# A change to a kernel

A Trainium2 kernel in Tile for eight cores. Each change is traced through the code before it is run; then its result is given, and at the end why.

## The inputs

From the reference program:

~~~python
D_MODEL = 1024
BATCH = 1
SEQ = 1024
DEPTH = 2
GRID_W = 64
ATTN_Q_HEADS = 8
ATTN_KV_HEADS = 2
ATTN_HEAD_DIM = 64
ATTN_WIDTH = ATTN_Q_HEADS * ATTN_HEAD_DIM
ATTN_KV_WIDTH = ATTN_KV_HEADS * ATTN_HEAD_DIM
Q_BLOCK = 128
RET_HEADS = 4
RET_HEAD_DIM = 128
RET_WIDTH = RET_HEADS * RET_HEAD_DIM
RET_CHUNK = 128
N_BRANCHES = 2
ROPE_THETA = 10000.0
EPS = 1e-6
IN_SPLITS = (ATTN_WIDTH, ATTN_KV_WIDTH, ATTN_KV_WIDTH, ATTN_WIDTH,
             RET_WIDTH, RET_WIDTH, RET_WIDTH, RET_WIDTH, N_BRANCHES * D_MODEL)
D_IN = sum(IN_SPLITS)
kernel_name = "hybrid_gqa_retention_gated_encoder"
_drawn_inputs = setup_float32
def setup_float32(seed: int = 0) -> dict:
    key = jax.random.key(0)
    ks = jax.random.split(key, 14)
    f32 = jnp.float32
    x = jax.random.normal(ks[0], (BATCH, SEQ, D_MODEL), f32)
    norm_g = 1.0 + 0.02 * jax.random.normal(ks[1], (DEPTH, D_MODEL), f32)
    w_in = jax.random.normal(ks[2], (DEPTH, D_MODEL, D_IN), f32) * D_MODEL ** -0.5
    attn_q_norm = 1.0 + 0.02 * jax.random.normal(ks[3], (DEPTH, ATTN_HEAD_DIM), f32)
    attn_k_norm = 1.0 + 0.02 * jax.random.normal(ks[4], (DEPTH, ATTN_HEAD_DIM), f32)
    base_logit = jnp.log(2.0 ** (5.0 + jnp.arange(RET_HEADS, dtype=f32)) - 1.0)
    ret_decay_fwd = base_logit[None] + 0.1 * jax.random.normal(ks[5], (DEPTH, RET_HEADS), f32)
    ret_decay_bwd = base_logit[None] + 0.1 * jax.random.normal(ks[6], (DEPTH, RET_HEADS), f32)
    ret_gn_w = 1.0 + 0.02 * jax.random.normal(ks[7], (DEPTH, RET_WIDTH), f32)
    w_branch_attn = jax.random.normal(ks[8], (DEPTH, ATTN_WIDTH, D_MODEL), f32) * ATTN_WIDTH ** -0.5
    w_branch_ret = jax.random.normal(ks[9], (DEPTH, RET_WIDTH, D_MODEL), f32) * RET_WIDTH ** -0.5
    w_out = jax.random.normal(ks[10], (DEPTH, D_MODEL, D_MODEL), f32) * D_MODEL ** -0.5
    final_norm_g = 1.0 + 0.02 * jax.random.normal(ks[11], (D_MODEL,), f32)
    return {"x": x, "norm_g": norm_g, "w_in": w_in, "attn_q_norm": attn_q_norm,
            "attn_k_norm": attn_k_norm, "ret_decay_fwd": ret_decay_fwd,
            "ret_decay_bwd": ret_decay_bwd, "ret_gn_w": ret_gn_w,
            "w_branch_attn": w_branch_attn, "w_branch_ret": w_branch_ret,
            "w_out": w_out, "final_norm_g": final_norm_g}
def setup_float32(seed=0):
    import zlib
    import numpy as np
    out = dict(_drawn_inputs(seed))
    spreads = {}
    factors = {'norm_g': 2.789,
     'attn_q_norm': 8.0,
     'attn_k_norm': 8.0,
     'ret_gn_w': 6.353,
     'final_norm_g': 2.831}
    for name, (base, spread) in spreads.items():
        noise = np.random.default_rng([zlib.crc32(name.encode()), seed]).standard_normal(out[name].shape)
        drawn = base * np.exp(spread * noise) if base else spread * noise
        out[name] = __import__('jax').numpy.asarray(drawn.astype(out[name].dtype))
    for name, factor in factors.items():
        out[name] = (out[name] * factor).astype(out[name].dtype)
    return out
def setup_inputs():
    return {k: jnp.asarray(v).astype(jnp.bfloat16) for k, v in setup_float32(0).items()}
~~~

## The kernel

This version passes the check below. Parts that the changes do not touch are left out, as marked.

~~~python
import numpy as np
from concourse import mybir, bass
from concourse.masks import make_identity
from concourse.libnrt import PhysicalAddress, get_dma_mask_from_physical, logical_to_physical_core_id
F32 = mybir.dt.float32
F16 = mybir.dt.float16
BF16 = mybir.dt.bfloat16
ALU = mybir.AluOpType
ACT = mybir.ActivationFunctionType
AX = mybir.AxisListType
P = 128
NR = 8
EPS = 1e-6
GROUP = [list(range(NR))]
QA, KA, VA, GA, QR, KR, VR, GR, GM = 0, 512, 640, 768, 1280, 1792, 2304, 2816, 3328
OFF_K, OFF_V, OFF_KR, OFF_VR, PAY = 0, 256, 388, 900, 1412
def input_shard_spec():
    return {"x": (None, ("core_a", "core_b"), None)}
def rope_tables():
# ... lines 20 to 22 left out
    for hd in (64, 128):
# ... lines 24 to 27 left out
        parts.append(np.stack([c, c], axis=2).reshape(1024, hd))
        parts.append(np.stack([-sn, sn], axis=2).reshape(1024, hd))
    return np.concatenate(parts, axis=1).astype(np.float16)
def kernel(tc, ins, outs):
    nc = tc.nc
    V, S, G, T = nc.vector, nc.scalar, nc.gpsimd, nc.tensor
    pid = nc.sync.partition_id()
    par = pid % 2
    rope_d = nc.inline_tensor(rope_tables(), name="rope_tab")
    rank_d = nc.inline_tensor((np.arange(NR, dtype=np.float32) * P).reshape(NR, 1), name="rank_tab")
    w_in, w_ba, w_br, w_o = ins["w_in"], ins["w_branch_attn"], ins["w_branch_ret"], ins["w_out"]
    dma_log = []
    def after(d, ins_):
# ... lines 41 to 50 stand in the diff
        return d
    with (
        tc.sbuf_pool(name="const", bufs=1) as cp,
        tc.sbuf_pool(name="wts", bufs=8) as wp,
        tc.sbuf_pool(name="work", bufs=1) as sp,
        tc.sbuf_pool(name="tmp", bufs=2) as tp,
        tc.psum_pool(name="psa", bufs=2) as pa,
        tc.psum_pool(name="psb", bufs=1) as pb,
        tc.psum_pool(name="psf", bufs=2) as pf,
        tc.psum_pool(name="pso", bufs=1) as po_,
        tc.manual_schedule(engines={mybir.EngineType.PE, mybir.EngineType.DVE, mybir.EngineType.Activation,
                                    mybir.EngineType.SP}),
    ):
        def t1k(shape, name):
            return tp.tile(shape, F16, name=name, tag="t1k", bufs=15)
        def t2k(shape, dt, name):
            return tp.tile(shape, dt, name=name, tag="t2k", bufs=3)
        rope = cp.tile([P, 2, 384], F16, name="rope")
        rk = cp.tile([P, 1], F32, name="rk")
        gn_rows = cp.tile([16, P], BF16, name="gn_rows")
        qkw = cp.tile([P, 2, 2, 64], BF16, name="qkw")
        dec = cp.tile([P, 2, 8], BF16, name="dec")
# ... lines 73 to 110 stand in the diff
            for nm, src in (("wba", w_ba[l]), ("wbr", w_br[l])):
                t = wp.tile([P, 2, 4, 512], BF16, name="wt", tag="w")
                v = src.rearrange("(k p) c -> p k c", p=P)
                for j, c in ((0, par * 512), (1, (1 - par) * 512)):
                    dd = ld(t[:, j], v[:, :, bass.ds(c, 512)])
                    if first:
                        after(dd, gate)
                    first = False
                d[nm] = t
            for j, c in ((0, par * 512), (1, (1 - par) * 512)):
                t = wp.tile([P, 4, 1024], BF16, name="wt", tag="w")
                for k2 in range(2):
# ... lines 123 to 128 stand in the diff
        ident = cp.tile([P, P], F16, name="ident")
        identb = cp.tile([16, 16], BF16, name="identb")
        mhalf = cp.tile([P, 8], F32, name="mhalf")
        kscale = cp.tile([P, 1], F32, name="kscale")
        wz = cp.tile([P, 512], F16, name="wz")
        V.memset(wz[:], 0.0)
        V.memset(mhalf[:], -0.5)
        V.memset(kscale[:], float(np.log(P ** -0.5)))
        iot = sp.tile([P, 8, P], F32, name="iot", tag="AT", bufs=2)
        G.iota(iot[:], pattern=[[-P, 8], [1, P]], base=0, channel_multiplier=-1, allow_small_or_imprecise_dtypes=True)
        make_identity(nc, ident32[:])
        pay = [cp.tile([P, PAY], F16, name=f"pay{l}") for l in range(2)]
        every = cp.tile([P, NR, PAY], F16, name="every")
        qT = cp.tile([65, 8, P], F16, name="qT")
        qrT = cp.tile([P, 4, P], F16, name="qrT")
        ug = cp.tile([P, 2, 512], F16, name="ug")
        tgR = cp.tile([P, 2, 512], F16, name="tgR")
        hTr = cp.tile([P, 8, P], F16, name="hTr")
        nmz = cp.tile([P, 8, 65], F16, name="nmz")
        G.memset(nmz[:], 0.0)
        for l in range(2):
            G.memset(pay[l][:, OFF_K:OFF_K + 256], 0.0)
            G.memset(pay[l][64:65, OFF_K:OFF_K + 256], 1.0)
            G.memset(pay[l][:, OFF_V:OFF_V + 132], 2.0)
        def keep_warm(n):
# ... lines 154 to 159 stand in the diff
        gT = cp.tile([P, 16], F32, name="gT")
        dpos = cp.tile([P, 8, P], F16, name="dpos")
        dneg = cp.tile([P, 8, P], F16, name="dneg")
        dm = cp.tile([P, 2, 4, 2, 2, P], F16, name="dm")
        atab = cp.tile([P, 2, 2, 2, 2, 64], F16, name="atab")
        x = cp.tile([P, 1024], F32, name="x")
        x16 = cp.tile([P, 1024], F16, name="x16")
        ssx = cp.tile([P, 2, 2], F32, name="ssx")
        def make_atab(l, t):
            sc = 0.125 if t == 0 else 1.0
            w_ = qkw[:, t, l, :]
            wv = w_.rearrange("p (a f j) -> p a f j", a=2, f=2)
            for m in range(2):
                V.scalar_tensor_tensor(atab[:, l, t, m, 0, :], rope[:, m, 0:64], sc, w_, ALU.mult, ALU.mult)
                sv = rope[:, m, 64:128].rearrange("p (a f j) -> p a f j", a=2, f=2)
# ... lines 175 to 180 stand in the diff
            eb = tp.tile([P, 8, P], F16, name="eb", bufs=2)
            S.activation(ef[:], dpos[:], ACT.Exp, scale=lg[:, i:i + 1], bias=kscale[:, 0:1])
            S.activation(eb[:], dneg[:], ACT.Exp, scale=nlg[:, 8 + i:9 + i], bias=kscale[:, 0:1])
            return h, ef, eb
        def mask_min(hm):
            h, ef, eb = hm
            s, hh = h // 2, h % 2
            for m in range(2):
                b = m ^ s
                V.tensor_tensor(dm[:, s, :, m, hh, :], ef[:, b::2, :], eb[:, b::2, :], ALU.min)
        def rstd_ms(ss, n, inv):
            ms = tp.tile([P, 8], F32, name="ms", bufs=4)
            r = tp.tile([P, 8], F32, name="rs", bufs=4)
            V.tensor_scalar(ms[:, 0:n], ss, inv, EPS, ALU.mult, ALU.add)
            with tc.high_priority():
                G.tensor_tensor(r[:, 0:n], ms[:, 0:n], mhalf[:, 0:n], ALU.pow)
            return r
        def rope_rot(dst, t, tabc, tabs, nh, hd):
            a = t1k([P, 512], "ra")
            b = t1k([P, 512], "rb")
# ... lines 201 to 204 left out
            V.tensor_tensor(av, tv, tabc.unsqueeze(1).to_broadcast([P, nh, hd]), ALU.mult)
# ... lines 206 to 208 left out
            for f in range(2):
                V.tensor_tensor(
                    b5[:, :, :, f, :], t5[:, :, :, 1 - f, :],
                    s4[:, :, f, :].unsqueeze(1).to_broadcast([P, nh, 2, q]), ALU.mult)
            V.tensor_tensor(dst, a[:, 0:n], b[:, 0:n], ALU.add)
        def sumsq(src, ss_col, eng):
            junk = t2k([P, 1024], F16, "junk")
            n = src.shape[-1]
            if eng == "act":
                S.activation(junk[:, 0:n], src, ACT.Square, accum_out=ss_col)
            else:
                V.tensor_tensor_reduce(junk[:, 0:n], src, src, 1.0, 0.0, ALU.mult, ALU.add, ss_col)
        def norm_pe(src, r):
            dg = tp.tile([P, P], F16, name="dg")
            V.tensor_scalar(dg[:], ident[:], r[:, 0:1], None, ALU.mult)
            pt = pa.tile([P, 8, P], F32, name="psa")
            for k in range(8):
# ... lines 226 to 236 stand in the diff
                r = lg_ % 8
                pd = logical_to_physical_core_id(lg_ - r + (r ^ 1), arm.node_id_4, trn_type="TRN2")
                yield r % 2, arm.pa, PhysicalAddress.from_phys(pd)
        def fused_pair(cc, sem, moves):
            for p_, me, peer in each_arm():
                ts = []
                for k, (dst, src0, src1) in enumerate(moves):
                    n = 8 // len(moves)
                    m0 = ((1 << n) - 1) << (k * n)
                    ts.append(bass.RemoteDMATransfer(
                        dma_engine_mask=m0, src=src0, dst=bass.Dst(dst(p_), rid=me.rid, pnc=me.pnc, write_sem=sem.sem)))
                    ts.append(bass.RemoteDMATransfer(
                        dma_engine_mask=m0 << 8, src=src1, dst=bass.Dst(dst(p_), rid=peer.rid, pnc=peer.pnc, write_sem=sem.sem)))
                cc.remote_dma_fused(ts)
        def to_peer(cc, sem, dst, src):
            for p_, me, peer in each_arm():
                cc.remote_dma(dst, src, remote_sem=sem, pid=peer.pnc, routing_id=peer.rid, dma_engine_mask=0xffff)
        dflat = dec[:].rearrange("p a b -> p (a b)")
        V.tensor_scalar(l1[:], dflat, -1.0, None, ALU.mult)
# ... lines 256 to 267 stand in the diff
            with tc.collective(replica_groups=GROUP, shared_outs=shared, sems=6) as cc:
                hTo = sp.tile([P, 8, P], F16, name="hTo")
                hTp = hTr
                if l == 0:
                    hTp = sp.tile([P, 8, P], F16, name="hTp", tag="goT")
                    ss0 = tp.tile([P, 8], F32, name="ss", bufs=4)
# ... lines 274 to 286 stand in the diff
                    make_atab(0, 1)
                    make_atab(0, 0)
                    V.tensor_scalar(dneg[:], iot[:], rk[:, 0:1], 0.0, ALU.add, ALU.min)
# ... lines 290 to 298 stand in the diff
                    to_peer(cc, cc.sems[4], hTr[:], hTo[:])
                    cc.wait_inc(cc.sems[4], 16, acquire=[hTr[:]])
                hTs = (hTo, hTp)
                def zmm(nm, m, c0, n, ps, ks=range(8)):
                    for k in ks:
                        T.matmul(ps, lhsT=hTs[m][:, k, :], rhs=w[nm][:, k, c0:c0 + n], start=(k == 0), stop=(k == 7))
                py = pay[l]
                qsT = sp.tile([64, 2, 4, P], F16, name="qsT")
                qsR = sp.tile([P, 2, 2, P], F16, name="qsR")
                ugs = sp.tile([P, 2, 512], F16, name="ugs", tag="mT")
                qro, qrr, kr_ = [None] * 2, [None] * 2, [None] * 2
                def sq_red(z, nh):
                    n = nh * 64
                    sq = t2k([P, 512], F32, "sq")
                    S.activation(sq[:, 0:n].rearrange("p (h d) -> p h d", h=nh), z, ACT.Square)
                    ss = tp.tile([P, 8], F32, name="ss", bufs=4)
                    return sq, ss
                def red_ms(sq, ss, nh):
                    V.tensor_reduce(ss[:, 0:nh], sq[:, 0:nh * 64].rearrange("p (h d) -> p h d", h=nh), AX.X, ALU.add)
                    return rstd_ms(ss[:, 0:nh], nh, 1.0 / 64)
                def q_copy(m, ps):
                    zq = t1k([P, 512], "zk")
                    S.copy(zq[:], ps[:, 0])
                    return zq
                def q_rope(m, zq):
                    qn = t1k([P, 256], "qn")
                    qrr[m] = t1k([P, 256], "krr")
                    rope_rot(qn[:], zq[:, 256:512], atab[:, l, 0, m, 0, :], atab[:, l, 0, m, 1, :], 4, 64)
                    rope_rot(qrr[m][:], zq[:, 0:256], rope[:, m, 128:256], rope[:, m, 256:384], 2, P)
                    return qn
                def q_scale(m, qn, rs):
                    qro[m] = t1k([P, 256], "qro")
                    V.tensor_tensor(
                        qro[m][:].rearrange("p (h d) -> p h d", h=4), qn[:].rearrange("p (h d) -> p h d", h=4),
                        rs[:, 0:4].unsqueeze(2).to_broadcast([P, 4, 64]), ALU.mult)
                def q_T(m):
                    pt = pb.tile([P, 6, P], F16, name="psb")
                    for h in range(4):
                        T.transpose(pt[0:64, 2 + h, :], qro[m][:, h * 64:(h + 1) * 64], ident[:])
                    for h in range(2):
                        T.transpose(pt[:, h, :], qrr[m][:, h * P:(h + 1) * P], ident[:])
                    V.tensor_copy(out=qsT[:, m], in_=pt[0:64, 2:6, :])
                    S.copy(qsR[:, m], pt[:, 0:2, :])
                def kr_copy(m, ps):
                    zr = t1k([P, 256], "zr")
                    S.copy(zr[:], ps[:, 0, 0:256])
                    S.copy(py[:, OFF_VR + m * 256:OFF_VR + (m + 1) * 256], ps[:, 0, 256:512])
                    kr_[m] = t1k([P, 256], "krr")
# ... lines 347 to 349 left out
                def kr_T():
                    pt = pb.tile([P, 2, 2, P], F16, name="psb")
                    for m in range(2):
                        for h in range(2):
                            T.transpose(pt[:, m, h, :], kr_[m][:, h * P:(h + 1) * P], ident[:])
                    return S.copy(py[:, OFF_KR:OFF_KR + 512].rearrange("p (m g q) -> p m g q", m=2, g=2), pt[:])
                def gg_out(m, ps):
                    th = t2k([P, 512], F32, "th")
                    S.activation(th[:], ps[:], ACT.Tanh, scale=0.5)
                    V.scalar_tensor_tensor(ugs[:, m], th[:], 1.0, ps[:], ALU.add, ALU.mult)
                def qslot():
                    return pa.tile([P, 2, 512], F32, name="psa")
                kps = pf.tile([P, 512], F32, name="psf")
                zk = t1k([P, 2, 128], "zk")
                def k_sq():
                    S.copy(zk[:], kps[:, 0:256].rearrange("p (m c) -> p m c", m=2))
                    r_ = sq_red(zk[:, :, 0:64], 2)
                    G.tensor_copy(out=py[:, OFF_V:OFF_V + 132].rearrange("p (m c) -> p m c", m=2)[:, :, 0:64], in_=zk[:, :, 64:128])
                    return r_
                def k_rope():
                    kn = t1k([P, 2, 64], "kn")
                    for m in range(2):
                        rope_rot(kn[:, m], zk[:, m, 0:64], atab[:, l, 1, m, 0, :], atab[:, l, 1, m, 1, :], 1, 64)
                    return kn
                zmm("kv", 0, 0, 128, kps[:, 0:128])
                if l == 0:
                    zmm("kv", 1, 0, 128, kps[:, 128:256])
                    sk = k_sq()
                    rsk = red_ms(*sk, 2)
                    kn = k_rope()
                q0 = qslot()
                zmm("q", 0, 0, 512, q0[:, 0])
                zq0 = q_copy(0, q0)
                sq0 = sq_red(zq0[:, 256:512].rearrange("p (h d) -> p h d", h=4), 4)
                if l == 1:
# ... lines 385 to 393 stand in the diff
                    rq0 = red_ms(*sq0, 4)
                    qn0 = q_rope(0, zq0)
                q1 = qslot()
                zmm("q", 1, 0, 512, q1[:, 0], range(0, 4) if l == 0 else range(8))
                def k_send():
# ... lines 399 to 405 stand in the diff
                if l == 0:
                    inca = k_send()
                    zmm("q", 1, 0, 512, q1[:, 0], range(4, 8))
# ... lines 409 to 414 stand in the diff
                    inca = k_send()
                rq1 = red_ms(*sq1, 4)
                q_T(0)
                qn1 = q_rope(1, zq1)
                zmm("kr", 0, 0, 512, r0_[:, 0], range(4, 8))
                zr0 = kr_copy(0, r0_)
                q_scale(1, qn1, rq1)
                r1_ = qslot()
                zmm("kr", 1, 0, 512, r1_[:, 0], range(0, 5))
                q_T(1)
                kr_rope(0, zr0)
                zmm("kr", 1, 0, 512, r1_[:, 0], range(5, 8))
                with tc.high_priority():
                    fused_pair(cc, cc.sems[1], [
# ... lines 429 to 439 stand in the diff
                cc.wait_inc(cc.sems[0], inca, acquire=[every[:, :, 0:OFF_KR]])
                cc.wait_inc(cc.sems[1], 16, acquire=[qT[:], qrT[:]])
                cc.wait_inc(cc.sems[5], incb, acquire=[every[:, :, OFF_KR:PAY]])
                load_late(l, w, gate)
                if l == 0:
                    wl = load_layer(1)
                ev = every
                goT = sp.tile([P, 8, P], F16, name="goT", tag="goT")
                goa = sp.tile([P, 512], F16, name="goa")
                tgL = sp.tile([P, 2, 512], F16, name="tgL", tag="tgL")
                tgs = sp.tile([P, 2, 512], F16, name="tgs", tag="tgs")
                def qk1(g, h):
                    ps = pa.tile([P, 2, 512], F32, name="psa")
                    for j in range(2):
                        T.matmul(ps[:, j], lhsT=qT[0:64, g * 4 + h, :],
                                 rhs=ev[0:64, g + 4 * j:g + 4 * j + 3:2, OFF_K:OFF_K + 256], start=True, stop=True)
                    V.tensor_reduce(nmz[:, g * 4 + h, 64:65], ps[:], AX.XY, ALU.max, negate=True)
                def nm_T(g):
                    pt = pb.tile([P, 4, P], F16, name="psb")
                    for h in range(4):
                        T.transpose(pt[0:65, h, :], nmz[:, g * 4 + h, :], ident[:])
                    V.tensor_copy(out=qT[64:65, g * 4:g * 4 + 4, :], in_=pt[64:65])
                PT = [None, None]
                def qk2(g, bs):
                    if PT[g] is None:
                        PT[g] = sp.tile([P, 4, 2, 4, P], F16, name="PT", tag="PT", bufs=2)
                    for b in bs:
                        j, m = b // 2, b % 2
                        ps = pf.tile([P, 512], F32, name="psf")
                        o = OFF_K + m * P
                        T.matmul(ps[:], lhsT=ev[0:65, 2 * j + g, o:o + P],
                                 rhs=qT[0:65, g * 4:g * 4 + 4, :], start=True, stop=True)
                        S.activation(PT[g][:, j, m].rearrange("p h q -> p (h q)"), ps[:], ACT.Exp)
                def av(g):
                    poa = po_.tile([P, 4, 65], F32, name="pso")
                    for h in range(4):
                        for j in range(4):
                            for m in range(2):
                                o = OFF_V + m * 66
                                T.matmul(poa[:, h, :], lhsT=PT[g][:, j, m, h, :], rhs=ev[:, 2 * j + g, o:o + 65],
                                         start=(j == 0 and m == 0), stop=(j == 3 and m == 1))
                    return poa
                def av_out(g, poa):
                    rec = tp.tile([P, 4, 1], F32, name="rec")
                    V.reciprocal(rec[:], poa[:, :, 64:65])
                    oa = t1k([P, 4, 64], "oa")
                    V.tensor_tensor(oa[:], poa[:, :, 0:64], rec[:].to_broadcast([P, 4, 64]), ALU.mult)
                    V.tensor_tensor(goa[:, g * 256:(g + 1) * 256], oa[:].rearrange("p h d -> p (h d)"),
                                    ug[:, g, 0:256], ALU.mult)
                def goa_T(g):
                    pt = pb.tile([P, 2, P], F16, name="psb")
                    for k in range(2):
                        T.transpose(pt[:, k, :], goa[:, g * 256 + k * P:g * 256 + (k + 1) * P], ident[:])
                    S.copy(goT[:, g * 2:g * 2 + 2, :], pt[:])
                ATs = [None, None]
                def ret_s(s, jj):
                    if ATs[s] is None:
                        ATs[s] = sp.tile([P, 4, 2, 2, P], F16, name="AT", tag="AT", bufs=2)
                    pr = pa.tile([P, 2, 2, 2, P], F32, name="psa")
                    for j2 in range(2):
                        j = jj * 2 + j2
                        for m in range(2):
                            for hh in range(2):
                                o = OFF_KR + (m * 2 + hh) * P
                                T.matmul(pr[:, j2, m, hh, :], lhsT=ev[:, 2 * j + s, o:o + P], rhs=qrT[:, s * 2 + hh, :],
                                         start=True, stop=True)
                    return pr
                def ret_m(s, jj, pr):
                    V.tensor_tensor(ATs[s][:, jj * 2:jj * 2 + 2], pr[:], dm[:, s, jj * 2:jj * 2 + 2], ALU.mult)
                def ret_av(s, por):
                    for hh in range(2):
                        for j in range(4):
                            for m in range(2):
                                o = OFF_VR + m * 256 + hh * P
                                T.matmul(por[:, s * 2 + hh, :], lhsT=ATs[s][:, j, m, hh, :], rhs=ev[:, 2 * j + s, o:o + P],
                                         start=(j == 0 and m == 0), stop=(j == 3 and m == 1))
                def gm_out(m, b, ps):
                    S.activation((tgL, tgs)[m][:, b], ps[:], ACT.Tanh, scale=0.5)
                qk1(0, 0)
                qk1(0, 1)
# ... lines 520 to 526 stand in the diff
                gg_out(1, g1_)
                fused_pair(cc, cc.sems[2], [(lambda p_: ug[:, p_, :], ugs[:, 0], ugs[:, 1])])
                cc.wait_inc(cc.sems[2], 16, acquire=[ug[:]])
                qk1(0, 3)
                mk.append(mask_exp(l, 2))
                mask_min(mk[1])
# ... lines 533 to 538 stand in the diff
                zmm("gm1", 1, 0, 512, ps[:], range(0, 2))
                qk2(0, (0, 1))
                qk1(1, 1)
                zmm("gm1", 1, 0, 512, ps[:], range(2, 4))
                qk2(0, (2, 3))
                qk1(1, 2)
                zmm("gm1", 1, 0, 512, ps[:], range(4, 6))
                qk2(0, (4, 5))
                qk1(1, 3)
                zmm("gm1", 1, 0, 512, ps[:], range(6, 8))
                qk2(0, (6, 7))
# ... lines 550 to 556 stand in the diff
                ret_m(0, 0, pr00)
                qk2(1, (0, 1))
                poa0 = av(0)
                pr01 = ret_s(0, 1)
                av_out(0, poa0)
                ret_m(0, 1, pr01)
                qk2(1, (2, 3))
                pr10 = ret_s(1, 0)
                mask_min(mk[3])
                ret_m(1, 0, pr10)
                qk2(1, (4, 5))
                goa_T(0)
                por = po_.tile([P, 4, P], F32, name="pso")
                ret_av(0, por)
# ... lines 571 to 587 stand in the diff
                    V.bn_stats(bst[:, h, :], orr[:, h, :])
# ... lines 589 to 671 stand in the diff
~~~

## The check

Each version is built for the chip and then run in the instruction-level simulator with its race detector on. The run must end, and the outputs must be finite and agree with the reference within bounds. A version can fail by a data race, a semaphore race, a deadlock, NaN or inf, wrong values, a read of memory that it has not written, or a refusal by the build. The simulator fills memory that was never written with NaN and refuses most reads of bytes that still belong to an earlier tile. Tile gives a tile its slot at its first write; tiles of one tag take their slots in the order in which the code first writes them, while other ready work may be reordered; a deadlock over slots is found when the kernel is built.

## Change 1, to the kernel above

~~~diff
--- before.py
+++ after.py
@@ -41,10 +41,10 @@
         tc.add_manual_dep(d.ins, ins_.ins.name,
                           mybir.DependencyInfo(mybir.DependencyClass.Sync, mybir.DependencyReason.DATA),
                           reason="load after exchange")
-    def ld(out, in_):
+    def ld(out, in_, depth=2):
         d = nc.sync.dma_start(out=out, in_=in_)
-        if len(dma_log) >= 2:
-            tc.add_manual_dep(d.ins, dma_log[-2].ins.name,
+        if len(dma_log) >= depth:
+            tc.add_manual_dep(d.ins, dma_log[-depth].ins.name,
                               mybir.DependencyInfo(mybir.DependencyClass.Sync, mybir.DependencyReason.DATA),
                               reason="bounded loads in flight")
         dma_log.append(d)
@@ -73,38 +73,36 @@
         gnw = cp.tile([P, 2, 512], BF16, name="gnw")
         fng = cp.tile([P, 1024], BF16, name="fng")
         xb = [sp.tile([P, 1024], BF16, name=f"xb{m}", tag=("tgL", "tgs")[m]) for m in range(2)]
-        nc.sync.dma_start(out=rk[:], in_=rank_d[bass.ds(pid, 1), :].to_broadcast([P, 1]))
         nc.sync.dma_start(out=xb[0][:], in_=ins["x"][0, bass.ds(par * P, P), :])
         nc.sync.dma_start(out=xb[1][:], in_=ins["x"][0, bass.ds((1 - par) * P, P), :])
         nc.scalar.dma_start(out=dec[:, 0, :], in_=ins["ret_decay_fwd"].rearrange("l h -> (l h)").partition_broadcast(P))
         nc.scalar.dma_start(out=dec[:, 1, :], in_=ins["ret_decay_bwd"].rearrange("l h -> (l h)").partition_broadcast(P))
+        nc.sync.dma_start(out=rk[:], in_=rank_d[bass.ds(pid, 1), :].to_broadcast([P, 1]))
         nc.scalar.dma_start(out=gn_rows[:], in_=ins["norm_g"].rearrange("l (k p) -> (l k) p", p=P))
-        def wload(src, cols, tag="w"):
+        def wload(src, cols, tag="w", depth=2):
             width = sum(n for _, n in cols)
             t = wp.tile([P, 8, width], BF16, name="wt", tag=tag, bufs=2 if tag == "wkv" else 8)
             v = src.rearrange("(k p) c -> p k c", p=P)
             o = 0
             for c, n in cols:
-                ld(t[:, :, o:o + n], v[:, :, bass.ds(c, n)])
+                ld(t[:, :, o:o + n], v[:, :, bass.ds(c, n)], depth)
                 o += n
             return t
         def load_layer(l):
             d = {}
             wi = w_in[l]
             d["kv"] = wload(wi, [(KA + par * 64, 64), (VA + par * 64, 64)], "wkv")
+            d["q"] = wload(wi, [(QR + par * 256, 256), (QA + par * 256, 256)])
             if l == 0:
                 nc.sync.dma_start(out=qkw[:, 0], in_=ins["attn_q_norm"].rearrange("l d -> (l d)").partition_broadcast(P))
                 nc.sync.dma_start(out=qkw[:, 1], in_=ins["attn_k_norm"].rearrange("l d -> (l d)").partition_broadcast(P))
                 nc.sync.dma_start(out=rope[:, 0], in_=rope_d[bass.ds(pid * P, P), :])
                 nc.sync.dma_start(out=rope[:, 1], in_=rope_d[bass.ds((pid // 2) * 256 + (1 - par) * P, P), :])
-            d["q"] = wload(wi, [(QR + par * 256, 256), (QA + par * 256, 256)])
             d["kr"] = wload(wi, [(KR + par * 256, 256), (VR + par * 256, 256)])
             d["gg"] = wload(wi, [(GA + par * 256, 256), (GR + par * 256, 256)])
-            if l == 0:
-                nc.sync.dma_start(out=gnw[:], in_=ins["ret_gn_w"].rearrange("l d -> (l d)").partition_broadcast(P))
             for b in range(2):
                 c0 = GM + b * 1024 + par * 512
-                d[f"gm{b}"] = wload(wi, [(c0, 256), (c0 + 256, 256)])
+                d[f"gm{b}"] = wload(wi, [(c0, 256), (c0 + 256, 256)], depth=2 - (l == 0))
             return d
         def load_late(l, d, gate):
             first = True
@@ -123,6 +121,7 @@
                     ld(t[:, k2 * 2:k2 * 2 + 2], w_o[l][bass.ds(c + k2 * 256, 256), :].rearrange("(k p) c -> p k c", p=P))
                 d[f"wo{j}"] = t
             if l == 0:
+                nc.sync.dma_start(out=gnw[:], in_=ins["ret_gn_w"].rearrange("l d -> (l d)").partition_broadcast(P))
                 nc.sync.dma_start(out=fng[:], in_=ins["final_norm_g"][:].partition_broadcast(P))
         wl = load_layer(0)
         ident32 = cp.tile([P, P], F32, name="ident32")
@@ -154,6 +153,7 @@
             ps = po_.tile([P, 512], F32, name="pso")
             for _ in range(n):
                 T.matmul(ps[:], lhsT=wz[:, 0:P], rhs=wz[:], start=True, stop=True)
+        junk1 = cp.tile([P, 1], F32, name="junk1")
         lg = cp.tile([P, 16], F32, name="lg")
         l1 = cp.tile([P, 16], F32, name="l1")
         nlg = cp.tile([P, 16], F32, name="nlg")
@@ -175,6 +175,12 @@
                 ov = atab[:, l, t, m, 1, :].rearrange("p (a f j) -> p a f j", a=2, f=2)
                 for f in range(2):
                     V.scalar_tensor_tensor(ov[:, :, f, :], sv[:, :, f, :], sc, wv[:, :, 1 - f, :], ALU.mult, ALU.mult)
+        def rstd_x(l):
+            ms = tp.tile([P, 8], F32, name="ms", bufs=4)
+            r = tp.tile([P, 8], F32, name="rs", bufs=4)
+            V.scalar_tensor_tensor(ms[:, 0:1], ssx[:, l, 1:2], 1.0 / 1024, ssx[:, l, 0:1], ALU.mult, ALU.add)
+            G.tensor_tensor(r[:, 0:1], ms[:, 0:1], mhalf[:, 0:1], ALU.pow)
+            return r
         def mask_exp(l, h):
             i = l * 4 + h
             ef = tp.tile([P, 8, P], F16, name="ef", bufs=2)
@@ -226,11 +232,9 @@
                 T.matmul(pt[:, k, :], lhsT=src[:, k * P:(k + 1) * P], rhs=dg[:], start=True, stop=True)
             return pt
         def norm_out(pt, l, dst):
-            for a, b in ((0, 2), (2, 5)):
+            for a, b in ((0, 2), (2, 5), (5, 8)):
                 V.tensor_tensor(dst[:, a:b], pt[:, a:b],
                                 gT[:, l * 8 + a:l * 8 + b].unsqueeze(2).to_broadcast([P, b - a, P]), ALU.mult)
-            for k in range(5, 8):
-                S.activation(dst[:, k], pt[:, k], ACT.Copy, scale=gT[:, l * 8 + k:l * 8 + k + 1])
         def each_arm():
             for arm in tc.SwitchCoreId([mybir.EngineType.Pool], n=256):
                 lg_ = arm.logical
@@ -256,12 +260,13 @@
         V.tensor_tensor(l1[:], l1[:], dflat, ALU.min)
         S.activation(l1[:], l1[:], ACT.Exp)
         S.activation(l1[:], l1[:], ACT.Ln, bias=1.0)
+        S.activation(junk1[:], kscale[:], ACT.Exp)
         V.tensor_copy(out=ident[:], in_=ident32[:])
         V.tensor_copy(out=identb[:], in_=ident32[0:16, 0:16])
         V.tensor_scalar(dpos[:], iot[:], rk[:, 0:1], 0.0, ALU.add, ALU.max)
         gps = pb.tile([P, 16], BF16, name="psb")
+        keep_warm(14)
         T.transpose(gps[:], gn_rows[:], identb[:])
-        keep_warm(14)
         for l in range(2):
             w = wl
             shared = [every[:], qT[:], qrT[:], ug[:], tgR[:], hTr[:]]
@@ -274,13 +279,13 @@
                     ss1 = tp.tile([P, 8], F32, name="ss", bufs=4)
                     sumsq(xb[0][:], ss0[:, 0:1], "dve")
                     r0 = rstd_ms(ss0[:, 0:1], 1, 1.0 / 1024)
-                    sumsq(xb[1][:], ss1[:, 0:1], "act")
+                    sumsq(xb[1][:], ss1[:, 0:1], "dve")
                     V.tensor_scalar(lg[:], dflat, 0.0, None, ALU.min)
                     V.tensor_tensor(lg[:], lg[:], l1[:], ALU.subtract)
                     V.tensor_scalar(nlg[:], lg[:], -1.0, None, ALU.mult)
                     V.tensor_copy(out=gT[:], in_=gps[:])
+                    r1 = rstd_ms(ss1[:, 0:1], 1, 1.0 / 1024)
                     pt0 = norm_pe(xb[0], r0)
-                    r1 = rstd_ms(ss1[:, 0:1], 1, 1.0 / 1024)
                     norm_out(pt0, l, hTo)
                     pt1 = norm_pe(xb[1], r1)
                     norm_out(pt1, l, hTp)
@@ -290,9 +295,7 @@
                     G.tensor_copy(out=x[:], in_=xb[0][:])
                 else:
                     keep_warm(10)
-                    ss = tp.tile([P, 8], F32, name="ss", bufs=4)
-                    V.tensor_tensor(ss[:, 0:1], ssx[:, 0, 0:1], ssx[:, 0, 1:2], ALU.add)
-                    r = rstd_ms(ss[:, 0:1], 1, 1.0 / 1024)
+                    r = rstd_x(0)
                     pt = norm_pe(x16, r)
                     keep_warm(4)
                     norm_out(pt, l, hTo)
@@ -385,9 +388,9 @@
                     zmm("kv", 1, 0, 128, kps[:, 128:256])
                     sk = k_sq()
                     rq0 = red_ms(*sq0, 4)
-                    qn0 = q_rope(0, zq0)
                     rsk = red_ms(*sk, 2)
                     kn = k_rope()
+                    qn0 = q_rope(0, zq0)
                 kro = t1k([P, 2, 64], "kro")
                 V.tensor_tensor(kro[:], kn[:], rsk[:, 0:2].unsqueeze(2).to_broadcast([P, 2, 64]), ALU.mult)
                 if l == 0:
@@ -399,7 +402,7 @@
                     pt = pb.tile([P, 4, P], F16, name="psb")
                     for m in range(2):
                         T.transpose(pt[0:64, m, :], kro[:, m], ident[:])
-                    V.tensor_copy(out=py[0:64, OFF_K:OFF_K + 256].rearrange("p (m c) -> p m c", m=2), in_=pt[0:64, 0:2, :])
+                    S.copy(py[0:64, OFF_K:OFF_K + 256].rearrange("p (m c) -> p m c", m=2), pt[0:64, 0:2, :])
                     with tc.high_priority():
                         return cc.remote_dma_broadcast_einops(every[:, :, 0:OFF_KR], py[:, 0:OFF_KR], remote_sem=cc.sems[0],
                                                               repeat="R p f -> S p R f")
@@ -409,6 +412,7 @@
                 q_scale(0, qn0, rq0)
                 zq1 = q_copy(1, q1)
                 sq1 = sq_red(zq1[:, 256:512].rearrange("p (h d) -> p h d", h=4), 4)
+                mk = [mask_exp(l, 0)]
                 r0_ = qslot()
                 zmm("kr", 0, 0, 512, r0_[:, 0], range(0, 4))
                 if l == 1:
@@ -429,11 +433,11 @@
                         (lambda p_: qT[0:64, p_ * 4:p_ * 4 + 4, :], qsT[:, 0], qsT[:, 1]),
                         (lambda p_: qrT[:, p_ * 2:p_ * 2 + 2, :], qsR[:, 0], qsR[:, 1])])
                 zr1 = kr_copy(1, r1_)
-                mk = [mask_exp(l, 0)]
                 kr_rope(1, zr1)
                 g0_ = pf.tile([P, 512], F32, name="psf")
                 zmm("gg", 0, 0, 512, g0_[:])
                 gate = kr_T()
+                mk.append(mask_exp(l, 1))
                 with tc.high_priority():
                     incb = cc.remote_dma_broadcast_einops(every[:, :, OFF_KR:PAY], py[:, OFF_KR:PAY], remote_sem=cc.sems[5],
                                                           repeat="R p f -> S p R f")
@@ -520,7 +524,6 @@
                 gg_out(0, g0_)
                 g1_ = pf.tile([P, 512], F32, name="psf")
                 zmm("gg", 1, 0, 512, g1_[:], range(0, 4))
-                mk.append(mask_exp(l, 1))
                 qk1(0, 2)
                 zmm("gg", 1, 0, 512, g1_[:], range(4, 8))
                 mask_min(mk[0])
@@ -533,6 +536,7 @@
                 ps = po_.tile([P, 512], F32, name="pso")
                 zmm("gm0", 1, 0, 512, ps[:])
                 gm_out(1, 0, ps)
+                mk.append(mask_exp(l, 3))
                 nm_T(0)
                 qk1(1, 0)
                 ps = po_.tile([P, 512], F32, name="pso")
@@ -550,7 +554,6 @@
                 gm_out(1, 1, ps)
                 to_peer(cc, cc.sems[3], tgR[:], tgs[:])
                 cc.wait_inc(cc.sems[3], 16, acquire=[tgR[:]])
-                mk.append(mask_exp(l, 3))
                 mask_min(mk[2])
                 pr00 = ret_s(0, 0)
                 nm_T(1)
@@ -571,17 +574,19 @@
                 pr11 = ret_s(1, 1)
                 ret_m(1, 1, pr11)
                 qk2(1, (6, 7))
-                ps = pf.tile([P, 512], F32, name="psf")
-                zmm("gm0", 0, 0, 512, ps[:])
-                gm_out(0, 0, ps)
+                ugw = sp.tile([P, 4, P], F16, name="ugw")
+                if l == 0:
+                    V.tensor_scalar(gnw[:], gnw[:], 0.5, None, ALU.mult)
+                G.tensor_tensor(ugw[:].rearrange("p (s h) c -> p s (h c)", s=2), ug[:, :, 256:512],
+                                gnw[:, l, :].rearrange("p (s c) -> p s c", s=2), ALU.mult)
+                gmp = pf.tile([P, 512], F32, name="psf")
+                zmm("gm0", 0, 0, 512, gmp[:], range(0, 3))
                 ret_av(1, por)
+                zmm("gm0", 0, 0, 512, gmp[:], range(3, 8))
                 orr = t2k([P, 4, P], F32, "orr")
                 S.copy(orr[:], por[:])
-                ugw = sp.tile([P, 2, 256], F16, name="ugw")
-                if l == 0:
-                    V.tensor_scalar(gnw[:], gnw[:], 0.5, None, ALU.mult)
-                G.tensor_tensor(ugw[:], ug[:, :, 256:512], gnw[:, l, :].rearrange("p (s c) -> p s c", s=2), ALU.mult)
-                gor = sp.tile([P, 512], F16, name="gor")
+                gm_out(0, 0, gmp)
+                gor = sp.tile([P, 4, P], F16, name="gor")
                 bst = tp.tile([P, 4, 6], F32, name="bst")
                 mv = tp.tile([P, 4, 2], F32, name="mv")
                 for h in range(4):
@@ -589,83 +594,95 @@
                 for h in range(4):
                     V.bn_aggr(mv[:, h, :], bst[:, h, :])
                 rr = rstd_ms(mv[:, :, 1], 4, 1.0)
-                ps = pf.tile([P, 512], F32, name="psf")
-                zmm("gm1", 0, 0, 512, ps[:], range(0, 4))
+                yr = t1k([P, 4, P], "yr")
+                for h in range(4):
+                    V.scalar_tensor_tensor(yr[:, h, :], orr[:, h, :], mv[:, h, 0:1], ugw[:, h, :], ALU.subtract, ALU.mult)
                 poa1 = av(1)
-                zmm("gm1", 0, 0, 512, ps[:], range(4, 8))
-                gm_out(0, 1, ps)
                 av_out(1, poa1)
                 goa_T(1)
-                yr = t1k([P, 512], "yr")
-                for h in range(4):
-                    V.tensor_scalar(yr[:, h * P:(h + 1) * P], orr[:, h, :], mv[:, h, 0:1], rr[:, h:h + 1], ALU.subtract, ALU.mult)
-                V.tensor_tensor(gor[:], yr[:], ugw[:].rearrange("p s c -> p (s c)"), ALU.mult)
-                if l == 0:
-                    make_atab(1, 1)
-                    make_atab(1, 0)
-                pss = [pa.tile([P, 2, 512], F32, name="psa") for c in range(2)]
+                V.tensor_tensor(gor[:], yr[:], rr[:, 0:4].unsqueeze(2).to_broadcast([P, 4, P]), ALU.mult)
+                pa_t = [pf.tile([P, 512], F32, name="psf") for c in range(2)]
+                pr_t = [pa.tile([P, 512], F32, name="psa") for c in range(2)]
                 def branch(nm, c):
                     i = 0 if nm == "wba" else 1
                     for k in range(4):
-                        T.matmul(pss[c][:, i], lhsT=goT[:, 4 * i + k, :], rhs=w[nm][:, c, k, :], start=(k == 0), stop=(k == 3))
+                        T.matmul((pa_t, pr_t)[i][c][:], lhsT=goT[:, 4 * i + k, :], rhs=w[nm][:, c, k, :],
+                                 start=(k == 0), stop=(k == 3))
+                gmq = po_.tile([P, 512], F32, name="pso")
+                zmm("gm1", 0, 0, 512, gmq[:], range(0, 2))
+                branch("wba", 1)
                 branch("wba", 0)
-                branch("wba", 1)
+                tg = (tgL, tgR)
+                m0 = [t1k([P, 512], "m0") for c in range(2)]
+                m1 = [t1k([P, 512], "m1") for c in range(2)]
+                mm = [t1k([P, 512], "mm") for c in range(2)]
                 pt = pb.tile([P, 4, P], F16, name="psb")
                 for k in range(4):
-                    T.transpose(pt[:, k, :], gor[:, k * P:(k + 1) * P], ident[:])
+                    T.transpose(pt[:, k, :], gor[:, k, :], ident[:])
                 S.copy(goT[:, 4:8, :], pt[:])
+                for c in (1, 0):
+                    V.scalar_tensor_tensor(m0[c][:], tg[c][:, 0], 1.0, pa_t[c][:], ALU.add, ALU.mult)
+                zmm("gm1", 0, 0, 512, gmq[:], range(2, 6))
+                branch("wbr", 1)
                 branch("wbr", 0)
-                branch("wbr", 1)
+                zmm("gm1", 0, 0, 512, gmq[:], range(6, 8))
+                gm_out(0, 1, gmq)
                 mT = sp.tile([P, 8, P], F16, name="mT", tag="mT")
                 po = [pf.tile([P, 512], F32, name="psf") for c in range(2)]
-                tg = (tgL, tgR)
-                m0 = [t1k([P, 512], "m0") for c in range(2)]
-                for c in range(2):
-                    V.scalar_tensor_tensor(m0[c][:], tg[c][:, 0], 1.0, pss[c][:, 0], ALU.add, ALU.mult)
-                for c in range(2):
-                    m1 = t1k([P, 512], "m1")
-                    mm = t1k([P, 512], "mm")
-                    V.scalar_tensor_tensor(m1[:], tg[c][:, 1], 1.0, pss[c][:, 1], ALU.add, ALU.mult)
-                    V.tensor_tensor(mm[:], m0[c][:], m1[:], ALU.add)
+                for c in (1, 0):
+                    V.scalar_tensor_tensor(m1[c][:], tg[c][:, 1], 1.0, pr_t[c][:], ALU.add, ALU.mult)
+                    V.tensor_tensor(mm[c][:], m0[c][:], m1[c][:], ALU.add)
                     pt = pb.tile([P, 4, P], F16, name="psb")
                     for k in range(4):
-                        T.transpose(pt[:, k, :], mm[:, k * P:(k + 1) * P], ident[:])
+                        T.transpose(pt[:, k, :], mm[c][:, k * P:(k + 1) * P], ident[:])
                     S.copy(mT[:, c * 4:c * 4 + 4, :], pt[:])
                     for o in range(2):
                         cs = slice(o * 512, o * 512 + 512)
                         for k in range(4):
                             T.matmul(po[o][:], lhsT=mT[:, c * 4 + k, :], rhs=w[f"wo{c}"][:, k, cs],
-                                     start=(c == 0 and k == 0), stop=(c == 1 and k == 3))
+                                     start=(c == 1 and k == 0), stop=(c == 0 and k == 3))
+                if l == 0:
+                    make_atab(1, 1)
+                    make_atab(1, 0)
                 for c in range(2):
                     cs = slice(c * 512, c * 512 + 512)
                     V.scalar_tensor_tensor(x[:, cs], po[c][:], 0.5, x[:, cs], ALU.mult, ALU.add)
                     sumsq(x[:, cs], ssx[:, l, c:c + 1], "act")
-                    if l == 0:
+                V.tensor_scalar(ssx[:, l, 0:1], ssx[:, l, 0:1], 1.0 / 1024, EPS, ALU.mult, ALU.add)
+                if l == 0:
+                    for c in range(2):
+                        cs = slice(c * 512, c * 512 + 512)
                         V.tensor_copy(out=x16[:, cs], in_=x[:, cs])
         ysend = sp.tile([P, 1024], BF16, name="ysend", tag="tgL")
         xf = sp.tile([P, 1024], F32, name="xf", tag="AT", bufs=2)
         G.tensor_tensor(xf[:, 0:512], x[:, 0:512], fng[:, 0:512], ALU.mult)
         V.tensor_tensor(xf[:, 512:1024], x[:, 512:1024], fng[:, 512:1024], ALU.mult)
-        ss = tp.tile([P, 8], F32, name="ss", bufs=4)
-        V.tensor_tensor(ss[:, 0:1], ssx[:, 1, 0:1], ssx[:, 1, 1:2], ALU.add)
-        r = rstd_ms(ss[:, 0:1], 1, 1.0 / 1024)
+        r = rstd_x(1)
         V.tensor_scalar(ysend[:, 0:512], xf[:, 0:512], r[:, 0:1], None, ALU.mult)
         S.activation(ysend[:, 512:1024], xf[:, 512:1024], ACT.Copy, scale=r[:, 0:1])
-        yev = [wp.tile([P, NR, 512], BF16, name=f"yev{c}", tag="w") for c in range(2)]
-        with tc.collective(replica_groups=GROUP, shared_outs=[yev[0][:], yev[1][:]], sems=2) as cc:
+        yn = wp.tile([P, 3, 1024], BF16, name="yn", tag="w")
+        yf = [wp.tile([P, 4, 512], BF16, name=f"yf{c}", tag="w") for c in range(2)]
+        with tc.collective(replica_groups=GROUP, shared_outs=[yn[:], yf[0][:], yf[1][:]], sems=3) as cc:
             for arm in tc.SwitchCoreId([mybir.EngineType.Pool], n=256):
                 rank = arm.logical % 8
                 phys = [logical_to_physical_core_id(arm.logical - rank + k, arm.node_id_4, trn_type="TRN2") for k in range(8)]
                 root = PhysicalAddress.from_phys(phys[0])
                 masks = [get_dma_mask_from_physical(p, phys[0]) for p in phys]
-                for c in range(2):
-                    cs = slice(c * 512, c * 512 + 512)
-                    cc.remote_dma(yev[c][:, rank, :], ysend[:, cs], remote_sem=cc.sems[c], pid=root.pnc, routing_id=root.rid,
-                                  dma_engine_mask=masks[rank])
-                if rank == 0:
+                to_root = dict(pid=root.pnc, routing_id=root.rid, dma_engine_mask=masks[rank])
+                if 1 <= rank < 4:
+                    cc.remote_dma(yn[:, rank - 1, :], ysend[:], remote_sem=cc.sems[0], **to_root)
+                elif rank >= 4:
                     for c in range(2):
-                        cc.wait_inc(cc.sems[c], sum(bin(k).count("1") for k in masks), acquire=[yev[c][:]])
+                        cc.remote_dma(yf[c][:, rank - 4, :], ysend[:, c * 512:c * 512 + 512], remote_sem=cc.sems[1 + c], **to_root)
+                else:
+                    cnt = [bin(k).count("1") for k in masks]
+                    cc.wait_entry_barrier(synchronizes=[yn[:], yf[0][:], yf[1][:]])
+                    cc.wait_inc(cc.sems[0], sum(cnt[1:4]), acquire=[yn[:]])
+                    cc.wait_inc(cc.sems[1], sum(cnt[4:]), acquire=[yf[0][:]])
+                    cc.wait_inc(cc.sems[2], sum(cnt[4:]), acquire=[yf[1][:]])
+        ov = outs[0][0].rearrange("(r p) c -> p r c", p=P)
         with tc.If(pid < 1):
+            nc.sync.dma_start(out=ov[:, 0, :], in_=ysend[:])
+            nc.sync.dma_start(out=ov[:, 1:4, :], in_=yn[:])
             for c in range(2):
-                cs = slice(c * 512, c * 512 + 512)
-                nc.sync.dma_start(out=outs[0][0].rearrange("(r p) c -> p r c", p=P)[:, :, cs], in_=yev[c][:])
+                nc.sync.dma_start(out=ov[:, 4:8, c * 512:c * 512 + 512], in_=yf[c][:])
~~~

### Trace

1. Hunks, in order.
- `ld` gains `depth`; it changes DMA dependencies only.
- Loads: `rk` moves behind `xb`; `qkw`/`rope` move behind `q`; `gnw` moves into `load_late`; layer 0's `gm` loads use depth 1.
- `junk1` [P,1] with an extra `ACT.Exp`; `keep_warm(14)` precedes the `gps` transpose.
- `rstd_x` uses `ssx`, tags `ms` and `rs`.
- `norm_out` is entirely on DVE; `sumsq(xb[1])` moves to DVE; `r1` is earlier.
- `q_rope(0)` follows `k_rope`; `py` K copy goes from DVE to ACT.
- `mask_exp` 0, 1 and 3 move earlier (tags `ef`, `eb`, bufs 2).
- Tail: `ugw` [P,4,P], `gmp` (psf), `gmq` (pso), `pa_t` (psf), `pr_t` (psa), `yr` and `gor` reformulated, c order reversed, `make_atab(1, ...)` later.
- Final gather: `yn`, `yf`, three semaphores, entry barrier, direct store of `ysend`.

2. Loads. Can SP block before `gnw` arrives? Tag `w` has 8 slots. Layer 0 takes q, kr, gg, gm0, gm1, wba, wbr, wo0, and wo1 needs q's slot. The last reader of q is `zmm("q", 1, ...)`, well before `V.tensor_scalar(gnw[:], gnw[:], 0.5, ...)`. The gate is `kr_T`'s copy, also earlier. `gnw` is traced before its first read and has no other reader. `depth=1` indexes `dma_log[-1]`, which exists. Closed.

3. Masks with two slots. Could a moved `mask_exp` wait on a later `mask_min`? Mask 2 needs slot 0, freed by `mask_min(mk[0])`, written above it. Mask 3 needs mask 1's slot, freed by `mask_min(mk[1])`, which stands before the `gm0` block. Layer 1's masks 0 and 1 need the slots of layer 0's masks 2 and 3, both consumed before. The list indices stay 0 to 3. `mask_exp(0, 0)` reads `dneg`, which DVE writes after `make_atab(0, 0)`, and those inputs are plain loads. No cycle.

4. `S.copy(py[0:64, OFF_K:...])` reads `pt` in PSUM and writes fp16 SBUF, legal for ScalarE. Its transposes need `kro`, whose DVE inputs are earlier. `norm_out` now reads 2+3+3 blocks, all 8 covered. `junk1` reads `kscale`, set by memset. Closed.

5. `rstd_x`: column 0 becomes ss0/1024 + EPS through the in-place `tensor_scalar`, then column 1/1024 is added. The sum is (ss0+ss1)/1024 + EPS, once per layer, raised to -0.5. Same value as before.

6. PSUM tail. psf: `gmp`, then `pa_t[1]`, `pa_t[0]`, then `po`. `gmp` is freed by `gm_out(0, 0, gmp)`; `pa_t` by the two m0 instructions, which need `tgL[:, 0]` (written by `gm_out(0, 0, ...)`) and `tgR`. They stand ahead of the `po` matmuls in code and on DVE. pso: `por` is freed by `S.copy(orr[:], por[:])`, then `poa1` by `av_out(1, ...)`, then `gmq`. psa: `pr_t` takes one bank in a two-bank slot, freed by `ret_m`. The interleaved groups `gmq`, `pa_t` and `pr_t` sit in different banks, so no `first_mm` clears another group. No wait runs backwards.

7. c order. `po` starts at c=1,k=0 and stops at c=0,k=3; `mT` blocks keep their index c*4+k. m1[0] needs `tgL[:, 1]` from `gm_out(0, 1, gmq)`, traced earlier. t1k has 15 slots and the tail opens under ten. Sound.

8. Gather. Sem 0 receives from ranks 1-3, waits `sum(cnt[1:4])`; sems 1 and 2 from ranks 4-7, wait `sum(cnt[4:])`. Each sender hits exactly one sem for `yn`, or one per half for `yf`. Indices 0..2 and 0..3 fit. Rank 0 sends nothing and has `wait_entry_barrier`. Output rows 0, 1:4, 4:8 are all written. The printed lines show no fault here.

9. `yr`. Old: `(orr - mean) * rr` in fp16, then times `ugw`. New: `(orr - mean) * ugw` written to `t1k` fp16, and only then `V.tensor_tensor(gor[:], yr[:], rr...)`. Algebraically equal, head index s*2+h matches, shapes match. But the stored intermediate is no longer normalized. Does it stay below 65504?

10. Magnitudes. `norm_g` carries 2.789 and `w_in` has std 1024^-0.5, so each projection has std about 2.79. The printed `q_rope` applies no norm to the retention q, and the rotation keeps size (`kr_rope`'s body is left out; no retention k norm appears in the printed lines). q·k over 128 dims has std about 88; `kscale` folds 128^-0.5 into the mask, giving about 7.8. Times v of 2.79: about 21.7 per source position.

11. Summation. Head 3 has decay about 1 - 1/256. With both directions the sum of squared weights is about 256 mid-sequence. The positions also share `w_in` columns: x rows have squared cosine about 1/1024, and the plain weights sum to about 440, adding 440²/1024, about 190. The std of `orr` is about 21.7 · sqrt(440), about 455. It is held in F32, so it is safe there.

12. Gate. `ugs` is (tanh+1)·z = 2·silu(z), and `gnw` is halved, so `ugw` is about silu(z)·6.35 with z of std 2.79. For large positive z the product is about 455 · 2.79 · 6.35 · n1 · n2, about 8060 · n1 · n2 with standard normals. fp16 ends at 65504, so n1·n2 above about 8.1 overflows. The tail probability with n2 positive is about 4e-5. Head 3 has 1024 · 128 = 131072 elements, so about five overflows are expected in layer 0, somewhat fewer for edge positions, and layer 1 offers another draw of the same size. Heads 0 to 2 are smaller and contribute little.

13. Does anything clip it? The `t1k` helper is fixed at `F16`; DVE computes in fp32 and converts at the write. No min or max lies between. The Trainium skill does not say whether that conversion saturates; ordinary IEEE conversion gives inf. Then inf · rr stays inf in `gor`, and passes through `goT` into `x`. In the old order rr (about 1/455) came first, leaving values near 150 at most.

14. Finding: slots, order, semaphores and indices close. The one fault is the range of `yr` in fp16: statistical, but likely with these scaled inputs, and it does not depend on the schedule. Forecast: inf arises in `yr` and spreads. Forecast: inf arises in `yr` and spreads as NaN. The remaining chance of passing is that the drawn extremes stay below 65504 or that the conversion saturates.

Verdict before the run: it produces NaN or inf (chance of passing: 27 in 100).

### Result

The version produced NaN or inf.

~~~text
concourse.bass_interp.WorkerFailure: Worker process crashed during simulation: 3 (exit code 1)
Worker 3 raised bass_rust.NonfiniteError: yr_1597 has 2 nonfinite elements, 0.0030517578125%
~~~

## Trying a fix

Steps 9 to 13 found this fault. On worker 3, `yr_1597` has 2 nonfinite elements; its [128, 4, 128] tile has 65536, and 2/65536 is 0.0030517578125%. This is the fp16 store of `(orr - mean) * ugw`, ahead of `rr`. The unnormalized product needs F32.

~~~diff
--- before.py
+++ after.py
@@ -595,5 +595,5 @@
                     V.bn_aggr(mv[:, h, :], bst[:, h, :])
                 rr = rstd_ms(mv[:, :, 1], 4, 1.0)
-                yr = t1k([P, 4, P], "yr")
+                yr = t2k([P, 4, P], F32, "yr")
                 for h in range(4):
                     V.scalar_tensor_tensor(yr[:, h, :], orr[:, h, :], mv[:, h, 0:1], ugw[:, h, :], ALU.subtract, ALU.mult)
~~~

F32 holds the product, and `rr` brings it down to a few hundred at most before the fp16 store in `gor`. The tile needs 2 KiB per partition, the size of a `t2k` slot, so space does not grow. Of the three slots `orr` holds one; the `th` tiles before it are already consumed, and `gor` frees `yr`. The main remaining risk is a fault in the later tail or the new final gather, which the stopped run may not have reached. Chance of passing: 82 in 100.

The patched version passed the check.

The run confirms that the F32 `yr` passes the check; it was not run on a chip. The patch cures the fault and keeps the early product with `ugw`. It gives up the fp16 intermediate and takes one of three `t2k` slots in place of a `t1k` slot. Multiplying by `rr` before `ugw` would also mend it, but takes back part of the change. No run tested the other hunks alone.

## Why change 1 failed

The rule is fp16's range: a tile that stores an unnormalised product must hold its largest value. The fault comes from the `F16` fixed in `t1k`. Before the change, `rr` was applied in the same instruction that subtracted the mean, so fp16 first received a group-normalised value and `ugw` came second.

A chip is harmed too, by the code: no finite fp16 value can hold these products, so infinity or a clipped number passes through `gor` and `goT` into `x`. Which of the two was not run.

The trace in hindsight. Steps 9 to 12 decided it, and they hold: `rr` applied after the fp16 store, then the range of the product. One remark is false: step 2 says `gnw` has no other reader, but `G.tensor_tensor(ugw[:]...)` reads `gnw[:, l, :]` in both layers. Those reads are written after the load and after the halving, so step 2's conclusion stands. The estimate is rough: step 11's shared-column term leaves out the rotation of the retention keys, and step 10 rested on the left-out body of `kr_rope`. Step 13's doubt about saturation is settled for the simulator, which reports nonfinite elements; for a chip it stays open. Its inf in `goT` was not run, since the simulator stopped at `yr`. The closed steps on slots, semaphores and the final gather agree with the patched version's pass.

To carry over. When a change moves a normalising factor behind another multiplication, estimate the largest unnormalised product with the test's scaled inputs and compare it with the range of the tile that stores it, here fp16's 65504.
